# A change to a kernel

A Trainium2 kernel in Tile. Each change is traced through the code before it is run; then its result is given, and at the end why.

## The inputs

From the reference program:

~~~python
D_MODEL = 1024
BATCH = 1
SEQ = 512
DEPTH = 2
CONV_CH = D_MODEL // 4
CONV_WIDTH = 31
MOBA_HEADS = 4
MOBA_HEAD_DIM = D_MODEL // 16
MOBA_WIDTH = MOBA_HEADS * MOBA_HEAD_DIM
MOBA_BLOCK = 256
MOBA_TOPK = 3
MOBA_Q_CHUNK = 64
GLA_HEADS = 4
GLA_WIDTH = D_MODEL // 2
GLA_DV = GLA_WIDTH // GLA_HEADS
GLA_DK = GLA_DV // 2
GLA_GATE_RANK = 16
GLA_TAU = 16.0
GLA_CHUNK = 32
MIX_WIDTH = CONV_CH + MOBA_WIDTH + GLA_WIDTH
D_FF = 2816
FFN_CONV_WIDTH = 3
NORM_EPS = 1e-6
NEG_INF = -1e30
COL_A = 2 * CONV_CH
COL_B = 3 * MOBA_WIDTH
COL_C_Q = GLA_HEADS * GLA_DK
COL_C_K = GLA_HEADS * GLA_DK
COL_C_V = GLA_WIDTH
COL_C_G = GLA_GATE_RANK
COL_C_R = GLA_WIDTH
COL_C = COL_C_Q + COL_C_K + COL_C_V + COL_C_G + COL_C_R
IN_COLS = COL_A + COL_B + COL_C
kernel_name = "hybrid_conformer_moba_gla_convffn"
_drawn_inputs = setup_inputs
def setup_inputs(seed: int = 0) -> dict:
    key = jax.random.key(seed)
    ks = jax.random.split(key, 20)
    f32 = jnp.float32
    n = lambda k, shape, s: jax.random.normal(k, shape, f32) * s
    return {
        "x": n(ks[0], (BATCH, SEQ, D_MODEL), 1.0),
        "norm_mix_g": 1.0 + n(ks[1], (DEPTH, D_MODEL), 0.05),
        "w_in": n(ks[2], (DEPTH, D_MODEL, IN_COLS), D_MODEL ** -0.5),
        "conv_w": n(ks[3], (DEPTH, CONV_WIDTH, CONV_CH), CONV_WIDTH ** -0.5),
        "conv_b": n(ks[4], (DEPTH, CONV_CH), 0.02),
        "conv_ln_g": 1.0 + n(ks[5], (DEPTH, CONV_CH), 0.05),
        "conv_ln_b": n(ks[6], (DEPTH, CONV_CH), 0.02),
        "moba_out_g": 1.0 + n(ks[7], (DEPTH, MOBA_WIDTH), 0.05),
        "gla_gate_w": n(ks[8], (DEPTH, GLA_GATE_RANK, GLA_HEADS * GLA_DK), GLA_GATE_RANK ** -0.5),
        "gla_gate_b": n(ks[9], (DEPTH, GLA_HEADS * GLA_DK), 0.1),
        "gla_out_g": 1.0 + n(ks[10], (DEPTH, GLA_WIDTH), 0.05),
        "w_out": n(ks[11], (DEPTH, MIX_WIDTH, D_MODEL), MIX_WIDTH ** -0.5),
        "norm_ffn_g": 1.0 + n(ks[12], (DEPTH, D_MODEL), 0.05),
        "ffn_w_up": n(ks[13], (DEPTH, D_MODEL, 2 * D_FF), D_MODEL ** -0.5),
        "ffn_conv_w": n(ks[14], (DEPTH, FFN_CONV_WIDTH, 2 * D_FF), FFN_CONV_WIDTH ** -0.5),
        "ffn_conv_b": n(ks[15], (DEPTH, 2 * D_FF), 0.02),
        "ffn_w_down": n(ks[16], (DEPTH, D_FF, D_MODEL), D_FF ** -0.5),
        "final_g": 1.0 + n(ks[17], (D_MODEL,), 0.05),
    }
def setup_inputs(seed=0):
    import zlib
    import numpy as np
    out = dict(_drawn_inputs(seed))
    spreads = {}
    factors = {'conv_b': 3.122, 'conv_ln_b': 5.706, 'ffn_conv_b': 2.952}
    for name, (base, spread) in spreads.items():
        noise = np.random.default_rng([zlib.crc32(name.encode()), seed]).standard_normal(out[name].shape)
        drawn = base * np.exp(spread * noise) if base else spread * noise
        out[name] = __import__('jax').numpy.asarray(drawn.astype(out[name].dtype))
    for name, factor in factors.items():
        out[name] = (out[name] * factor).astype(out[name].dtype)
    return out
~~~

## The kernel

This version passes the check below. Parts that the changes do not touch are left out, as marked.

~~~python
from contextlib import ExitStack
import concourse.bass as bass
import concourse.tile as tile
from concourse import mybir
from concourse.masks import make_identity
from concourse._compat import with_exitstack
F32 = mybir.dt.float32
F32R = mybir.dt.float32r
BF16 = mybir.dt.bfloat16
U32 = mybir.dt.uint32
I32 = mybir.dt.int32
AF = mybir.ActivationFunctionType
ALU = mybir.AluOpType
AX = mybir.AxisListType
P = 128
S = 512
NT = S // P
DEPTH = 2
D = 1024
KD = D // P
CW = 31
NH = 4
DFF = 2816
NFF = DFF // P
PARTS = [8, 8, 6]
OFFS = [0, 8, 16]
VBW = 272
WSLOT = 4 * VBW
GW = 3 * P
CHAN = {"av0": 0, "av1": 128, "ag0": 256, "ag1": 384, "bq0": 512, "bq1": 640, "bk0": 768, "bk1": 896,
        "cq0": 1280, "cq1": 1408, "ck0": 1536, "ck1": 1664,
        "r0": 2320, "r1": 2448, "r2": 2576, "r3": 2704}
TOKS = {"vb": VBW}
WIDE = {"v": S}
PLAN = [("av0", "ag0", "av1"), ("ag1",), ("vb",), ("bq0",), ("bk0",), ("bq1",), ("bk1",),
        ("ck0",), ("cq0",), ("ck1",), ("cq1",), ("v",), ("r0",), ("r1",), ("r2",), ("r3",)]
UNITS = [n for p in PLAN for n in p if len(p) == 1 and n in CHAN]
EPS = 1e-6
LN_EPS = 1e-5
NEG = -1e30
TB = 48
NPSM = 3
NPSX = 8 - NPSM
NW = 3
NRAW = 3
WARM = 7
APRIO, GPRIO, CPRIO = 4, 3, 6
VLIM = 2500.0
VLIM2 = 2500.0
NSTEP = 4
SPARE = 4
NHALF = 4
NWB = 5
H = S // 2
PAIRS = [j for j in range(9, 22) if j % 5]
DPER = 2
NRAWJ = 3
Q = 4 * P
C_NM, C_CW, C_CB, C_LG, C_LB, C_MG, C_GB, C_GG, C_NF, C_FW, C_FB = (
    0, 8, 70, 72, 74, 76, 78, 80, 84, 92, 224)
NCOL = 268
def ffn_plan():
    p, due, k = [], [], 0
    for j in range(NRAWJ + 2, NFF):
        if k + 1 < len(PARTS) and j == OFFS[k] + PARTS[k] + 1:
            due += [("down", k, m) for m in range(KD)]
            k += 1
        p += [("pair", j, None)] if j in PAIRS else [("up", 2 * j, None), ("up", 2 * j + 1, None)]
        n = (len(due) if j + 1 == NFF else DPER) if due else 0
        p += due[:n]
        due = due[n:]
    return p
FFN = ffn_plan()
def bc(ap, shape):
    return ap.to_broadcast(shape)
def key(ap):
    return ap.tensor.name if hasattr(ap, "tensor") else ap.name
def pairs(n):
    e = [0] * (n % 2) + list(range(n % 2, n + 1, 2))
    return list(zip(e[:-1], e[1:]))
def free(ap):
    n = 1
    for s in ap.shape[1:]:
        n *= s
    return n
class Clock:
    def __init__(self):
        self.t = {"PE": 0.0, "V": 0.0, "A": 0.0, "G": 0.0, "D": 0.0}
        self.ready, self.last, self.read = {}, {}, {}
    def dma(self, out):
        t = max(self.t["D"], max(self.t["PE"], self.last.get(key(out), 0.0)) + 1600.0)
        t += free(out) * P * 4 / 360.0
        self.t["D"] = t
        self.ready[key(out)] = t + 900.0
    def book(self, eng, cost, outs, ins, lat):
        t = self.t[eng]
        for a in ins:
            t = max(t, self.ready.get(key(a), 0.0))
        for a in outs:
            t = max(t, self.ready.get(key(a), 0.0) - lat)
        t += cost
        self.t[eng] = t
        for a in outs:
            self.ready[key(a)] = t + lat
        if eng != "PE":
            for a in ins:
                self.read[key(a)] = True
        for a in list(ins) + list(outs):
            self.last[key(a)] = max(self.last.get(key(a), 0.0), t)
ACT_SETS = {AF.Exp: "natural_log_exp_and_others", AF.Ln: "natural_log_exp_and_others",
            AF.Silu: "silu_and_others", AF.Sigmoid: "sigmoid_and_others"}
class Eng:
    def __init__(self, name, eng, clock):
        self.n, self.e, self.c, self.set = name, eng, clock, None
    def __getattr__(self, fn):
        real = getattr(self.e, fn)
        def call(*a, **k):
            ap = [x for x in a if hasattr(x, "shape")]
            kp = [v for n, v in k.items() if hasattr(v, "shape") and n not in ("out", "accum_out")]
            outs = [k["out"]] if "out" in k else ap[:1]
            ins = (ap if "out" in k else ap[1:]) + kp
            if k.get("accum_out") is not None:
                outs = outs + [k["accum_out"]]
            o = outs[0]
            n = max([free(o)] + ([free(ins[0])] if fn == "tensor_reduce" else []))
            scal = sum(1 for x in ins if free(x) == 1 and n > 1)
            lat = 130.0
            if self.n == "PE":
                lat = 220.0
                w, mv = (ins[0], ins[1])
                m, nn = free(w), free(mv)
                if fn == "transpose":
                    cost = 109.0
                elif w.dtype == F32:
                    cost = 1.667 * max(nn, m)
                else:
                    cost = max(nn / 2.4, m / 1.2 if w.dtype == F32R else 50.0) + 2.5
            elif self.n == "A":
                lat = 220.0
                cost = 109.0 + 0.803 * n + 93.0 * (scal > 0)
                if fn == "activation":
                    want = ACT_SETS.get(a[2])
                    if want and want != self.set:
                        self.e.preload_act_table_set(want)
                        self.set = want
                        cost += 1283.0
            elif self.n == "V":
                psum = any(bass.MemoryType.PSUM in str(getattr(x, "space", "")) for x in [o] + ins)
                fast = fn in ("tensor_copy", "tensor_scalar", "memset") and not psum
                cost = 66.0 + (0.53 if fast else 1.045) * n + 61.0 * (scal > 0)
            else:
                cost = 100.0 + (2.2 if len(ins) > 1 else 1.8) * n
            self.c.book(self.n, cost, outs, ins, lat)
            return real(*a, **k)
        return call
@with_exitstack
def trunk(ctx, tc, xT, wg, wi, wvb, wc, wo, wug, wuh, wu, ws, wdg, wd, cols, gatew, fing, outT):
    nc = tc.nc
    clk = Clock()
    V, A, G, PE = (Eng("V", nc.vector, clk), Eng("A", nc.scalar, clk),
                   Eng("G", nc.gpsimd, clk), Eng("PE", nc.tensor, clk))
    const = ctx.enter_context(tc.tile_pool(name="const", bufs=1))
    wraw = ctx.enter_context(tc.tile_pool(name="wraw", bufs=NRAW))
    whi_p = ctx.enter_context(tc.tile_pool(name="whi", bufs=NWB))
    wlo_p = ctx.enter_context(tc.tile_pool(name="wlo", bufs=NWB))
    pad = ctx.enter_context(tc.tile_pool(name="pad", bufs=4))
    tmp = ctx.enter_context(tc.tile_pool(name="tmp", bufs=TB))
    mxp = ctx.enter_context(tc.tile_pool(name="mxp", bufs=1))
    small = ctx.enter_context(tc.tile_pool(name="small", bufs=4))
    psm = ctx.enter_context(tc.tile_pool(name="psm", bufs=NPSM, space=bass.MemoryType.PSUM))
    psx = ctx.enter_context(tc.tile_pool(name="psx", bufs=NPSX, space=bass.MemoryType.PSUM))
    ctx.enter_context(tc.manual_schedule())
    def T(dt=F32):
        return tmp.tile([P, S], dt, tag="t", name="t")
    pm_ring, px_live, px_free, lent, hold = [], [], [0.0] * NPSX, set(), set()
    was_read = lambda k: clk.read.get(k) and k not in hold
    def PM():
        if len(pm_ring) >= NPSM:
            old = pm_ring[-NPSM]
            if not was_read(old) and len(px_free) >= SPARE and min(px_free) <= clk.t["PE"]:
                t = PX()
                lent.add(key(t))
                return t
            force(lambda: was_read(old))
        t = psm.tile([P, S], F32, tag="m", name="pm")
        if len(pm_ring) >= NPSM:
            clk.ready[key(t)] = clk.last[pm_ring[-NPSM]] + 150.0
        pm_ring.append(key(t))
        return t
    def PX():
        assert px_free, "no bank"
        px_free.sort()
        t = psx.tile([P, S], F32, tag="x", name="px")
        clk.ready[key(t)] = px_free.pop(0)
        px_live.append(key(t))
        return t
    def fin(t):
        px_live.remove(key(t))
        px_free.append(clk.last[key(t)] + 150.0)
    def sm(w, tag, dt=F32):
        return small.tile([P, w], dt, tag=tag, name=tag)
    jobs = []
    class Job:
        def __init__(self, gen, prio):
            self.gen, self.prio, self.done, self.wait = gen, prio, False, 0.0
            i = 0
            while i < len(jobs) and jobs[i].prio <= prio:
                i += 1
            jobs.insert(i, self)
        def due(self):
            w = self.wait
            if callable(w):
                return w()
            return w
        def step(self):
# ... lines 216 to 225 left out
            for a in y or ():
                if isinstance(a, int):
                    n = a
                else:
                    t = max(t, clk.ready.get(key(a), 0.0))
            if n:
                self.wait = lambda: max(t, sorted(px_free)[n - 1]) if len(px_free) >= n else INF
            else:
                self.wait = t
    def tick():
        for j in list(jobs):
            n = 0
            while not j.done and n < NSTEP:
                now = clk.t["PE"]
                if j.due() > now:
                    break
                if j.prio >= 5 and clk.t["V"] > now + VLIM:
                    break
                if j.prio >= 2 and max(clk.t["V"], clk.t["A"]) > now + VLIM2:
                    break
                j.step()
                n += 1
    def force(cond):
        while not cond():
            ds = [(j.due(), i) for i, j in enumerate(jobs)]
            now = clk.t["PE"]
            ok = [i for d, i in ds if d <= now]
            if ok:
                jobs[ok[0]].step()
            else:
                d, i = min(ds)
                assert d < 1e12, "stuck"
                clk.t["PE"] = d
    INF = 1e15
    pieces = []
    for l in range(DEPTH):
# ... lines 262 to 274 left out
        nu = 2 * NRAWJ - 2
        for what, a, b in FFN:
            if what == "up":
                pieces += [(wu[l, nu], KD * P)]
                nu += 1
            elif what == "pair":
                i = PAIRS.index(a)
                pieces += [(ws[l, i, 0], 2 * Q, "first"), (ws[l, i, 1], 2 * Q, "second")]
            elif what == "down":
                o, n = OFFS[a], PARTS[a]
                pieces += [(wd[l, b, :, o * P:(o + n) * P], n * P)]
        o, n = OFFS[-1], PARTS[-1]
        pieces += [(wdg[l, :, a * GW:b * GW], (b - a) * GW) for a, b in pairs(n)]
        pieces += [(wd[l, m, :, o * P:(o + n) * P], n * P) for m in range(3, KD)]
    st = {"next": 0, "dma": 0, "split": 0, "live": 0, "held": 0, "q": 1}
    raws, loaded = {}, {}
    AHEAD = 2
    def dma_piece():
        i = st["dma"]
        if i < len(pieces):
            st["dma"] += 1
            ap, n = pieces[i][:2]
            raw = wraw.tile([P, WSLOT], F32, tag="w", name="wraw")
# ... lines 298 to 301 left out
            if i == 0:
                load(x_sb[0], xT[:, 0, :])
                nc.sync.dma_start(out=raw[:, cut:n], in_=ap[:, cut:])
            for x in behind.pop(i, ()):
                load(*x)
    def whole(n):
        return (whi_p.tile([P, WSLOT], F32R, tag="w", name="whi")[:, :n],
                wlo_p.tile([P, WSLOT], F32R, tag="w", name="wlo")[:, :n])
    def split_piece():
# ... lines 311 to 329 left out
        def sums():
            yield lambda: max(arrived(), clk.ready[key(raws[i - 1])])
            ra, rb = raws[i - 1], raws[i]
            s1, s3, s4, s2 = ra[:, :Q], ra[:, Q:2 * Q], rb[:, :Q], T()
# ... lines 334 to 344 left out
            dma_piece()
            ready.append(1)
            yield [rb]
            A.activation(hi2[:, Q:], s4, AF.Copy)
            V.tensor_tensor(lo2[:, :Q], s2, hi2.bitcast(F32)[:, :Q], op=ALU.subtract)
            yield [hi2]
            V.tensor_tensor(lo2[:, Q:], s4, hi2.bitcast(F32)[:, Q:], op=ALU.subtract)
            ready.append(2)
            yield lambda: 0.0 if st["q"] else INF
            st["q"] -= 1
            hi3 = whi_p.tile([P, Q], F32R, tag="q", bufs=1, name="qhi")
            lo3 = wlo_p.tile([P, Q], F32R, tag="q", bufs=1, name="qlo")
            A.activation(hi3, rb[:, Q:2 * Q], AF.Copy)
            yield [hi3]
            V.tensor_tensor(lo3, rb[:, Q:2 * Q], hi3.bitcast(F32), op=ALU.subtract)
            q.extend((hi3, lo3))
            del raws[i]
            dma_piece()
        hi, lo = whole(n)
        if kind == "second":
            hi2, lo2 = whole(n)
            q, ready = [], []
            loaded[i] = ((hi, lo), (hi2, lo2), q, ready), Job(sums(), 0)
        else:
            loaded[i] = ((hi, lo),), Job(gen(), 0)
    def ahead():
        while st["split"] < min(len(pieces), st["next"] + AHEAD):
            if st["live"] + (2 if pieces[st["split"]][2:] == ("second",) else 1) > NWB:
                break
            split_piece()
    def done(n):
        st["live"] -= n
        st["held"] -= n
        ahead()
    def get(n=1):
        st["live"] -= st["held"]
        i = st["next"]
        st["next"] += n
        while st["split"] < i + n:
            split_piece()
        ahead()
        r = [loaded.pop(i + j) for j in range(n)]
        force(lambda: all(x[1].done for x in r))
        st["held"] = n
        return [y for x in r for y in x[0]]
    def mm3(ps, lh, ll, rh, rl, start, stop):
        PE.matmul(ps, lh, rh, start=start, stop=False)
        PE.matmul(ps, lh, rl, start=False, stop=False)
        PE.matmul(ps, ll, rh, start=False, stop=stop)
        tick()
    def need(r):
        if not isinstance(r, list):
            return r
        force(lambda: len(r) == 2)
        return r
    def unit(rhs, on_done):
        (hi, lo), = get()
        hi = hi.rearrange("p (k c) -> p k c", c=P)
        lo = lo.rearrange("p (k c) -> p k c", c=P)
        ps = PM()
        K = len(rhs)
        for k in range(K):
            r = need(rhs[k])
            mm3(ps, hi[:, k, :], lo[:, k, :], r[0], r[1], k == 0, k == K - 1)
        post(on_done(ps), ps)
    def group(rhs, on_done):
        K = len(rhs)
        ps = [PM() for _ in range(3)]
        for k0, k1 in pairs(K):
            (hi, lo), = get()
            cs = [[slice((k - k0) * GW + j * P, (k - k0) * GW + (j + 1) * P) for j in range(3)]
                  for k in range(k0, k1)]
            if k0 == 0:
                for k in range(k0, k1):
                    r = need(rhs[k])
                    for i, (w, x) in enumerate(((hi, r[0]), (lo, r[0]), (hi, r[1]))):
                        for j in range(3):
                            PE.matmul(ps[j], w[:, cs[k - k0][j]], x, start=k == 0 and i == 0, stop=False)
                        tick()
                continue
            for j in range(3):
                for k in range(k0, k1):
                    r = need(rhs[k])
                    c = cs[k - k0][j]
                    mm3(ps[j], hi[:, c], lo[:, c], r[0], r[1], False, k == K - 1)
                if k1 == K:
                    post(on_done[j](ps[j]), ps[j])
    def pair_unit(B, on_done):
        (ah, al), = get()
        st["next"] += 1
        i = st["next"] - 1
        while st["split"] < i + 1:
            force(lambda: st["live"] + 2 <= NWB)
            split_piece()
        quads, _ = loaded.pop(i)
        st["held"] += 2
        k4 = lambda t: t.rearrange("p (k c) -> p k c", c=P)
        cut = lambda hl, a: [k4(t[:, a * Q:(a + 1) * Q]) for t in hl]
        ready = lambda n: force(lambda: len(quads[3]) >= n)
        b1, b2 = PM(), PM()
        hold.update((key(b1), key(b2)))
        left, right = slice(0, H), slice(H, S)
        def product(o, w, b, start, stop=False):
            for k in range(KD // 2):
                r = need(b[k])
                for i, (x, y) in enumerate(((w[0], r[0]), (w[0], r[1]), (w[1], r[0]))):
                    PE.matmul(o, x[:, k, :], y, start=start and k + i == 0, stop=stop and k + 1 == KD // 2 and i == 2,
                              skip_group_check=True)
                tick()
        product(b1[:, left], cut((ah, al), 1), B["11"], True)
        ready(1)
        product(b1[:, right], cut(quads[0], 0), B["d"], False)
        product(b2[:, left], cut((ah, al), 0), B["21t"], True)
        done(1)
        t = {}
        j1 = post(on_done(0, b1, b2, t), b1, b2)
        ready(2)
        product(b2[:, right], cut(quads[1], 0), B["t"], False)
        j2 = post(on_done(1, b1, b2, t), b2)
        force(lambda: j1.done)
        force(lambda: len(quads[2]) == 2)
        product(b1[:, left], cut(quads[2], 0), B["21"], False)
        st["q"] += 1
        product(b1[:, right], cut(quads[1], 1), B["22"], False, True)
        done(1)
        force(lambda: j2.done)
        product(b2[:, right], cut(quads[0], 1), B["e"], False, True)
        post(on_done(2, b1, b2, t), b1, b2)
    def unit_tok(lhs, w, on_done):
        ws = get(2)
        hs = [a.rearrange("p (k c) -> p k c", c=w) for a, _ in ws]
        ls = [b.rearrange("p (k c) -> p k c", c=w) for _, b in ws]
        for tb in range(NT):
            ps = PM()
            sl = slice(tb * P, (tb + 1) * P)
            for k in range(KD):
                mm3(ps[:, :w], lhs[k][0][:, sl], lhs[k][1][:, sl], hs[k // 4][:, k % 4, :],
                    ls[k // 4][:, k % 4, :], k == 0, k == KD - 1)
            post(on_done(tb, ps), ps)
    def wide_tok(lhs, on_done):
        force(lambda: px_free)
        spare = PX()
        lent.add(key(spare))
        ps = [PM() for _ in range(NT - 1)] + [spare]
        for k0 in range(0, KD, 2):
            (hi, lo), = get()
            hi = hi.rearrange("p (k c) -> p k c", c=S)
            lo = lo.rearrange("p (k c) -> p k c", c=S)
            for tb in range(NT):
                sl = slice(tb * P, (tb + 1) * P)
                for k in (k0, k0 + 1):
                    r = need(lhs[k])
                    mm3(ps[tb], r[0][:, sl], r[1][:, sl], hi[:, k - k0, :], lo[:, k - k0, :], k == 0, k == KD - 1)
                if k0 + 2 == KD:
                    post(on_done(tb, ps[tb]), ps[tb])
    def back(ps):
        if key(ps) in lent and was_read(key(ps)):
            lent.remove(key(ps))
            fin(ps)
    def post(gen, *ps):
        def g():
            yield list(ps)
            for y in gen:
                for p in ps:
                    back(p)
                yield y
            for p in ps:
                back(p)
        j = Job(g(), 1)
        j.step()
        return j
    x_sb = [const.tile([P, S], F32, name=f"x{m}") for m in range(KD)]
    col_sb = const.tile([P, DEPTH, NCOL], F32, name="col_sb")
    g0_sb = const.tile([P, KD], F32, name="g0_sb")
    nc.scalar.dma_start(out=g0_sb, in_=cols[:, 0, C_NM:C_NM + KD])
    fg_sb = const.tile([P, KD], F32, name="fg_sb")
    gw_sb = T()[:17].rearrange("p (l c) -> p l c", l=DEPTH)
    def load(tile_, ap):
        nc.sync.dma_start(out=tile_, in_=ap)
        clk.dma(tile_)
    behind = {2: [(x_sb[k], xT[:, k, :]) for k in range(4, KD)],
              3: [(col_sb, cols), (gw_sb, gatew), (fg_sb, fing)]}
    dma_piece()
    for k in range(1, 4):
        if k == 2:
            dma_piece()
        load(x_sb[k], xT[:, k, :])
    if NRAW > 2:
        dma_piece()
    ones = const.tile([P, P], F32, name="ones")
    V.memset(ones, 1.0)
    mean_f = const.tile([P, P], F32, name="mean_f")
    V.memset(mean_f, -0.5 / D)
    mean_d = const.tile([P, P], F32R, name="mean_d")
    V.tensor_copy(out=mean_d, in_=mean_f)
    eps_sb = const.tile([P, 2], F32, name="eps_sb")
    V.memset(eps_sb[:, 0:1], EPS)
    V.memset(eps_sb[:, 1:2], LN_EPS)
    mean_c = const.tile([P, 2, P], F32R, name="mean_c")
    V.tensor_scalar(mean_c[:, 0, :], ones, 1.0 / 256, None, op0=ALU.mult)
    V.tensor_scalar(mean_c[:, 1, :], ones, -0.5 / 256, None, op0=ALU.mult)
    zerob = const.tile([P, P], BF16, name="zerob")
    V.memset(zerob, 0.0)
    warm = small.tile([P, 1], F32, tag="warm", name="warm")
    A.activation(warm, ones[:, 0:1], AF.Exp)
    pw = psx.tile([P, S], F32, tag="x", name="pw")
    for _ in range(WARM):
        nc.tensor.matmul(pw, zerob, bc(zerob.unsqueeze(1), [P, NT, P]), start=True, stop=True)
    ident = const.tile([P, P], F32, name="ident")
    nc.gpsimd.memset(ident, 0.0)
    nc.gpsimd.affine_select(out=ident, in_=ident, compare_op=ALU.not_equal, fill=1.0, base=0,
                            pattern=[[-1, P]], channel_multiplier=1)
    identr = const.tile([P, P], F32R, name="identr")
    nc.gpsimd.tensor_copy(out=identr, in_=ident)
    cmaskf = const.tile([P, P], F32, name="cmaskf")
    nc.gpsimd.memset(cmaskf, 0.0)
    nc.gpsimd.affine_select(out=cmaskf, in_=cmaskf, compare_op=ALU.is_ge, fill=NEG, base=0,
                            pattern=[[-1, P]], channel_multiplier=1)
    cmask = const.tile([P, P], F32R, name="cmask")
    nc.gpsimd.tensor_copy(out=cmask, in_=cmaskf)
    sel = const.tile([P, P], F32, name="sel")
# ... lines 566 to 569 left out
    gate_w = const.tile([96, DEPTH, 256], F32R, name="gate_w")
    gate_0 = const.tile([96, S], F32, name="gate_0")
    nc.gpsimd.memset(gate_0, 0.0)
    def gate_weights():
        yield lambda: max(2e4, clk.ready.get(key(gw_sb), INF))
        A.activation(gate_w.rearrange("p l c -> p (l c)"), gate_0, AF.Copy)
        for r in (16, 80):
            nc.gpsimd.affine_select(out=gate_0, in_=gate_0, compare_op=ALU.not_equal, fill=1.0, base=-r,
                                    pattern=[[0, S]], channel_multiplier=1)
        yield [gate_w]
        A.activation(gate_w[0:17], gw_sb, AF.Copy)
        A.activation(gate_w[32:49], gw_sb, AF.Copy)
        yield [gate_w]
        V.tensor_tensor(gate_w[64:81], gw_sb, gate_w.bitcast(F32)[0:17], op=ALU.subtract)
    Job(gate_weights(), 4)
    rst = const.tile([P, S], BF16, name="rst")
    nc.gpsimd.memset(rst, 1.0)
    nc.gpsimd.memset(rst.rearrange("p (c j) -> p c j", j=32)[:, :, 0:1], 0.0)
    def rsqrt_cols(y, v, inv_n, eps):
        w = y.shape[-1]
        u, t = sm(w, "ru"), sm(w, "rt")
        s = y.bitcast(I32)
        V.tensor_scalar(u, v, inv_n, eps, op0=ALU.mult, op1=ALU.add)
        V.tensor_scalar(s, u.bitcast(I32), 1, None, op0=ALU.logical_shift_right)
        V.tensor_scalar(s, s, -1.0, float(0x5F3759DF), op0=ALU.mult, op1=ALU.add)
        V.tensor_scalar(u, u, -0.5, None, op0=ALU.mult)
        for _ in range(3):
            V.tensor_tensor(t, y, y, op=ALU.mult)
            V.tensor_tensor(t, t, u, op=ALU.mult)
            V.scalar_tensor_tensor(y, t, 1.5, y, op0=ALU.add, op1=ALU.mult)
    def row_sums(acc, w, c):
        hi, lo = T(F32R), T(F32R)
        A.activation(hi, acc, AF.Copy)
        yield [hi]
        V.tensor_tensor(lo, acc, hi.bitcast(F32), op=ALU.subtract)
        yield [lo, 1]
        ps = PX()
        PE.matmul(ps, w, hi, start=True, stop=False)
        PE.matmul(ps, w, lo, start=False, stop=True)
        c.append(ps)
    def row_rsqrt(ps, eps_c, eps, out):
        n = free(ps)
        y, t = T(), T()
        y, t = y[:, :n], t[:, :n]
        A.activation(y, ps, AF.Ln, scale=-2.0, bias=eps_c)
        A.activation(y, y, AF.Exp, scale=-0.5)
        A.activation(t, y, AF.Square)
        yield [t]
        V.scalar_tensor_tensor(t, ps, -0.5 * eps, t, op0=ALU.add, op1=ALU.mult)
        V.scalar_tensor_tensor(out, t, 1.5, y, op0=ALU.add, op1=ALU.mult)
    def split_scaled(src, col, r):
        hi, lo = T(F32R), T(F32R)
        A.activation(hi, src, AF.Copy, scale=col)
        V.scalar_tensor_tensor(lo, src, col, hi.bitcast(F32), op0=ALU.mult, op1=ALU.subtract)
        r += [hi, lo]
    def split(src, r):
        hi, lo = T(F32R), T(F32R)
        A.activation(hi, src, AF.Copy)
        V.tensor_tensor(lo, src, hi.bitcast(F32), op=ALU.subtract)
        r += [hi, lo]
    class Norm:
        def __init__(self, cols=True):
            self.acc, self.n, self.cols = None, 0, cols
            self.rb, self.rcol = None, None
        def add(self, chunk):
            sq = T()
            A.activation(sq, chunk, AF.Square)
            if self.acc is None:
                self.acc = sq
            else:
                V.tensor_tensor(self.acc, self.acc, sq, op=ALU.add)
            self.n += 1
            if self.n == KD:
                Job(self.scales(), 1)
        def scales(self):
            yield [self.acc]
            o = []
            yield from row_sums(self.acc, mean_d, o)
            yield [o[0]]
            rb = mxp.tile([P, S], F32, tag="rb", bufs=1, name="rb")
            yield from row_rsqrt(o[0], eps_sb[:, 0:1], EPS, rb)
            fin(o[0])
            self.rb = rb
            if self.cols:
                Job(self.columns(), 5)
        def columns(self):
            r3 = lambda t: t.rearrange("p (t i) -> p t i", i=P)
            yield [self.rb]
            t, rcol = T(), sm(NT, "rcol")
            V.tensor_tensor(r3(t), r3(self.rb), bc(ident.unsqueeze(1), [P, NT, P]), op=ALU.mult)
            V.tensor_reduce(rcol, r3(t), axis=AX.X, op=ALU.add)
            self.rcol = rcol
    def residual_job(m, ps, gcol, norm, r):
        V.tensor_tensor(x_sb[m], ps, x_sb[m], op=ALU.add)
        yield [x_sb[m]]
        if gcol is not None:
            split_scaled(x_sb[m], gcol, r)
        if norm is not None:
            norm.add(x_sb[m])
        return
        yield
    def last_blocks(ks):
        acc = T()
        def full(m):
            def f(ps):
                V.tensor_tensor(x_sb[m], ps, x_sb[m], op=ALU.add)
                yield [x_sb[m]]
                if m == 0:
                    A.activation(acc, x_sb[m], AF.Square)
                else:
                    sq = T()
                    A.activation(sq, x_sb[m], AF.Square)
                    yield [sq]
                    V.tensor_tensor(acc, acc, sq, op=ALU.add)
                A.activation(x_sb[m], x_sb[m], AF.Copy, scale=fg_sb[:, m:m + 1])
# ... lines 685 to 706 left out
        def finish(hs):
            ps = stat[hs.start][:, :H]
            yield [ps]
            rb = T()[:, :H]
            yield from row_rsqrt(ps, eps_sb[:, 0:1], EPS, rb)
            fin(ps)
            Job(output(hs, rb), 7)
        def output(hs, rb):
            yield [rb]
            for a, b in pairs(KD + 1):
                b = min(b, KD)
                ot = T()
                for m in range(a, b):
                    V.tensor_tensor(ot[:, (m - a) * H:(m - a + 1) * H], x_sb[m][:, hs], rb, op=ALU.mult)
                nc.sync.dma_start(out=outT[:, a:b, hs], in_=ot[:, :(b - a) * H].rearrange("p (i t) -> p i t", t=H))
                yield
# ... lines 723 to 726 left out
        K = len(ks)
        for hs in (slice(0, H), slice(H, S)):
            for m in range(KD - NHALF, KD):
                hi, lo = (w.rearrange("p (k c) -> p k c", c=P) for w in ws[m - KD + NHALF])
                ps = PM()
                for k in range(K):
                    r = need(ks[k])
                    mm3(ps[:, :H], hi[:, k, :], lo[:, k, :], r[0][:, hs], r[1][:, hs], k == 0, k == K - 1)
                post(half(m, hs)(ps), ps)
    def conv_module(l, hs, out, silu_ok):
        cw = lambda c, j: col_sb[:, l, C_CW + c * CW + j:C_CW + c * CW + j + 1]
# ... lines 738 to 779 left out
    def attention(l, qT, kT, kl, vb, out, flags):
# ... lines 781 to 783 left out
        def scores(qb, hs):
            n = (qb + 1) * P
            ps = PX()
            for i, h in enumerate(hs):
                o = ps[:, i * n:(i + 1) * n]
                q = qT[h][:, qb * P:n]
                PE.matmul(o, q, kT[h][:, :n], start=True, stop=False, skip_group_check=True)
                PE.matmul(o, q, kl[h][:, :n], start=False, stop=False, skip_group_check=True)
                PE.matmul(o[:, qb * P:n], identr, cmask, start=False, stop=True, skip_group_check=True)
            return ps
        def probs(qb, hs, ps):
            n, m = (qb + 1) * P, len(hs)
            mx = sm(NH, "mx")
            V.tensor_reduce(mx[:, :m], ps[:, :m * n].rearrange("p (h n) -> p h n", n=n), axis=AX.X,
                            op=ALU.max, negate=True)
            pr = T()
            for i, h in enumerate(hs):
                A.activation(pr[:, i * n:(i + 1) * n], ps[:, i * n:(i + 1) * n], AF.Exp, bias=mx[:, i:i + 1],
                             accum_out=rsum[:, qb * NH + h:qb * NH + h + 1])
            fin(ps)
            return pr
        def turn(qb, hs, pr):
            pt = PX()
            for b in range((qb + 1) * len(hs)):
                PE.transpose(pt[:, b * P:(b + 1) * P], pr[:, b * P:(b + 1) * P], ident)
            return pt
        def copy(qb, hs, pt):
            n = (qb + 1) * len(hs) * P
            pT = T()
            A.copy(out=pT[:, :n], in_=pt[:, :n])
            fin(pt)
            return pT
        def values(qb, hs, pT):
# ... lines 817 to 819 left out
            for i, h in enumerate(hs):
                for kb in range(qb + 1):
                    for r in range(0, P, 64):
                        c = (i * (qb + 1) + kb) * P + r
                        PE.matmul(po[g][r:r + 64, (qb % 2) * 256 + h * 64:(qb % 2) * 256 + h * 64 + 64],
                                  pT[:, c:c + 64], vb[:, kb, h * 64:h * 64 + 64],
                                  start=(heads[g] == 0 and i == 0 and kb == 0),
                                  stop=(heads[g] + i + 1 == 2 * NH and kb == qb), skip_group_check=True)
            heads[g] += len(hs)
        v3 = lambda t: t.rearrange("p (h d) -> p h d", d=64)
        yield list(qT) + list(kT) + list(kl) + [vb, 1]
        todo = [(0, (0, 1, 2, 3)), (1, (0, 1)), (1, (2, 3))] + [(qb, (h,)) for qb in (2, 3) for h in range(NH)]
        ended = []
        def worker():
            while todo:
                qb, hs = todo.pop(0)
                yield [1]
                ps = scores(qb, hs)
# ... lines 838 to 846 left out
                if heads[g] == 2 * NH:
                    yield [po[g]]
                    A.copy(out=o_all[g].rearrange("p t c -> p (t c)"), in_=po[g])
                    fin(po[g])
                    ended.append(g)
        for _ in range(NW):
            Job(worker(), APRIO)
        yield lambda: 0.0 if len(ended) == 2 else INF
        flags["att_exp"] = True
        yield [rsum] + o_all
# ... lines 857 to 880 left out
    def gla_gates(l, vb, kT, qT, res, flags, qbd):
# ... lines 882 to 894 left out
        for p in range(2):
# ... lines 896 to 909 left out
            V.tensor_tensor_scan(g, rst, mz, 0.0, op0=ALU.mult, op1=ALU.subtract)
            gs.append(g)
        for p in range(2):
            g = gs[p]
            yield [g, kT[p], qT[p]]
            g4 = g.rearrange("p (c j) -> p c j", j=32)
            gam = small.tile([P, 16], F32, tag="gam", bufs=2, name="gam")
# ... lines 917 to 922 left out
            dec = small.tile([P, NT, 4], F32, tag="dec", bufs=2, name="dec")
# ... lines 924 to 927 left out
            pre = small.tile([P, NT, 4], F32, tag="pre", bufs=2, name="pre")
# ... lines 929 to 933 left out
            yield [qT[p]]
            qbd.append([T().rearrange("p (h c) -> p h c", h=2) for _ in range(2)])
            for b in range(2):
                nc.gpsimd.memset(qbd[p][b], 0.0)
# ... lines 938 to 940 left out
            ka = mxp.tile([P, NT, 5 * P], F32, tag="kall", bufs=2, name="kall")
# ... lines 942 to 956 left out
            for a in range(1, 4):
                V.tensor_tensor(q4(qc, a), q4(qT[p], a), bc(pre[:, :, a - 1:a], [P, NT, 32]), op=ALU.mult)
            res.append((ka, qT[p], qc, pre))
        flags["gla_exp"] = True
    def gla_state(res, v, out):
        for p in range(2):
# ... lines 963 to 991 left out
            fin(ps)
            out.append(s_)
    def gla_scores(p, res, qbd):
        ka = res[p][0]
        pa = [PX(), PX()]
        for a in range(3, -1, -1):
            w = 32 * (a + 1)
            for tb in range(NT):
                b, i = divmod(tb, 2)
                o = pa[b][:w].rearrange("p (h t j) -> p h t j", h=2, t=2)
                PE.matmul(o[:, :, i, a * 32:a * 32 + 32], ka[:, tb, a * P:a * P + w],
                          qbd[p][b][:, :, i * P + a * 32:i * P + a * 32 + 32],
                          start=(i == 0 and a == 3), stop=(i == 1 and a == 0), skip_group_check=True)
        return pa
    def gla_mask(pa, AT):
        for a in range(4):
            w = 32 * (a + 1)
            o = AT[:w, :, :, a * 32:a * 32 + 32]
            V.copy_predicated(o, bc(sel_u[:w, a * 32:a * 32 + 32].unsqueeze(1).unsqueeze(1), [w, 2, 2, 32]),
                              pa[:w].rearrange("p (h t j) -> p h t j", h=2, t=2)[:, :, :, a * 32:a * 32 + 32])
        fin(pa)
    def gla_values(p, b, res, st_, v, AT):
# ... lines 1014 to 1016 left out
        for t in range(2):
            for hh in range(2):
                h = 2 * p + hh
                PE.matmul(o[:, t, hh, :], AT[:, hh, t, :], v[2 * b + t][:, h * P:(h + 1) * P],
                          start=t == 0 and hh == 0, stop=False, skip_group_check=True)
        for t in range(2):
            tb = 2 * b + t
# ... lines 1024 to 1028 left out
    def gla_attn(l, res, st_, v, sr, outs, sr_ok, qbd):
# ... lines 1030 to 1056 left out
        for p in range(2):
            for b in range(2):
                for i in range(4):
                    c = (2 * p + b) * 4 + i
                    V.tensor_scalar(obs[p, b][:, i * P:(i + 1) * P], obs[p, b][:, i * P:(i + 1) * P],
                                    rs[:, c:c + 1], None, op0=ALU.mult)
            for hh in range(2):
                h = 2 * p + hh
# ... lines 1065 to 1079 left out
        def first(m=m):
            yield lambda: clk.ready.get(key(x_sb[m]), INF)
            split_scaled(x_sb[m], g0_sb[:, m:m + 1], xg[m])
            norm.add(x_sb[m])
        Job(first(), 0 if m < 2 else 1)
    for l in range(DEPTH):
        flags = {}
        cnt = {"v": 0, "r": 0, "b": 0, "c": 0, "a": 0, "vb": 0}
        silu_ok = lambda: flags.get("att_exp") and flags.get("gla_exp")
        ya, yb, yc = [[], []], [[], []], [[], [], [], []]
        hs = [pad.tile([P, 30 + S], F32, tag="p", name="hp") for _ in range(2)]
# ... lines 1091 to 1093 left out
        vb = mxp.tile([P, NT, VBW], F32, tag="vb", name="vb")
        ck, cq, v, sr = ([None] * n for n in (2, 2, NT, NH))
        gres, gst, qbd = [], [], []
        rb_due = lambda norm=norm: clk.ready[key(norm.rb)] if norm.rb is not None else INF
        rc_due = lambda norm=norm: clk.ready[key(norm.rcol)] if norm.rcol is not None else INF
        def glu(what, c, norm=norm):
            def g(ps):
                yield rb_due
                if what == "val":
                    V.tensor_tensor(hs[c][:, 30:], ps, norm.rb, op=ALU.mult)
                    cnt["a"] += 1
# ... lines 1105 to 1117 left out
            def g(ps):
                yield rb_due
                q = T()
                V.scalar_tensor_tensor(q, ps, 0.125, norm.rb, op0=ALU.mult, op1=ALU.mult)
                yield [q]
                for hh in range(2):
                    own, oth = (slice(64 * i, 64 * i + 64) for i in (hh, 1 - hh))
                    t = q2[2 * c + hh]
                    A.activation(t[own], q[own], AF.Copy)
                    V.tensor_tensor(t[oth], q[own], t.bitcast(F32)[own], op=ALU.subtract)
                cnt["b"] += 1
            return g
        def att_k(c, norm=norm):
# ... lines 1131 to 1147 left out
            return g
        def chan(dsts, i, scale, what, norm=norm):
            def g(ps):
                yield rb_due
                dst = dsts[i] = T()
                if scale is None:
                    V.tensor_tensor(dst, ps, norm.rb, op=ALU.mult)
                else:
                    V.scalar_tensor_tensor(dst, ps, scale, norm.rb, op0=ALU.mult, op1=ALU.mult)
                cnt[what] += 1
            return g
        def toks(dst, w, what, norm=norm):
            def f(tb, ps):
                yield rc_due
                if dst is v:
                    v[tb] = T()
                A.activation(v[tb] if dst is v else dst[:, tb, :], ps[:, :w], AF.Copy, scale=norm.rcol[:, tb:tb + 1])
                cnt[what] += 1
            return f
        handlers = {}
        for c in range(2):
# ... lines 1169 to 1172 left out
            handlers[f"cq{c}"] = chan(cq, c, 0.125, "c")
            handlers[f"ck{c}"] = chan(ck, c, None, "c")
        handlers["v"] = toks(v, S, "v")
        for h in range(NH):
            handlers[f"r{h}"] = chan(sr, h, None, "r")
        handlers["vb"] = toks(vb, VBW, "vb")
        def att_job():
            yield lambda: 0.0 if cnt["b"] == 4 and cnt["vb"] == NT else INF
            yield from attention(l, q2, k2, kl, vb, yb, flags)
        def gla_job():
            yield lambda: 0.0 if cnt["c"] == 4 and cnt["vb"] == NT else INF
            yield from gla_gates(l, vb, ck, cq, gres, flags, qbd)
            yield lambda: 0.0 if cnt["v"] == NT else INF
            yield from gla_state(gres, v, gst)
            yield from gla_attn(l, gres, gst, v, sr, yc, lambda: flags.get("silu_r"), qbd)
        def conv_job():
            yield lambda: 0.0 if cnt["a"] == 6 else INF
            yield from conv_module(l, hs, ya, silu_ok)
        def silu_job():
            yield lambda: 0.0 if cnt["r"] == NH and silu_ok() else INF
            for tb in range(NT):
                A.activation(sr[tb], sr[tb], AF.Silu)
                yield
            flags["silu_r"] = True
        for job, prio in ((att_job, APRIO), (gla_job, GPRIO), (conv_job, CPRIO), (silu_job, 3)):
            Job(job(), prio)
        for names in PLAN:
            if len(names) == 3:
                group(xg, [handlers[n] for n in names])
            elif names[0] in TOKS:
# ... lines 1203 to 1209 left out
        for part, ys in ((0, ya + yb), (1, yc)):
            for mp in range(4):
# ... lines 1212 to 1220 left out
                for mm in range(2):
                    m = 2 * mp + mm
                    if part:
                        gcol = col_sb[:, l, C_NF + m:C_NF + m + 1]
                        post(residual_job(m, pp[mm], gcol, norm2, xg2[m]), pp[mm])
                    else:
                        post(residual_job(m, pp[mm], None, None, None), pp[mm])
        xg, norm = xg2, norm2
        nnorm = Norm()
        nxg = [[] for _ in range(KD)]
        gT_ = [[] for _ in range(NFF)]
        conv_out = {}
        pads = {"n": 4}
        def take_pad():
            pads["n"] -= 1
            u = pad.tile([P, 30 + S], F32, tag="p", name="u")
            nc.gpsimd.memset(u[:, 0:2], 0.0)
            return u
        def ffn_block(half, j, raw, norm=norm):
            def g(ps):
                if raw:
                    yield lambda: clk.ready[key(norm.rb)] if norm.rb is not None else INF
                yield lambda: 0.0 if pads["n"] else INF
                u = take_pad()
                if raw:
                    V.tensor_tensor(u[:, 2:2 + S], ps, norm.rb, op=ALU.mult)
                else:
                    A.copy(out=u[:, 2:2 + S], in_=ps)
                yield from taps(half, j, u)
            return g
        def taps(half, j, u):
                cj = half * NFF + j
                fw = lambda w: col_sb[:, l, C_FW + w * 44 + cj:C_FW + w * 44 + cj + 1]
                t = T()
# ... lines 1255 to 1265 left out
                if (1 - half, j) in conv_out:
                    a, b = conv_out.pop((0, j)), conv_out.pop((1, j))
                    yield [a, b]
                    V.tensor_tensor(a, a, b, op=ALU.mult)
# ... lines 1270 to 1275 left out
        def ffn_pair(j):
            def g(step, b1, b2, t):
                if step == 0:
                    t["s"] = T()
                    A.copy(out=t["s"], in_=b1)
                    t["w"] = T()
                    return
                s, w = t["s"], t["w"]
                yield [s]
                if step == 1:
                    V.tensor_tensor(w[:, :H], b2[:, H:], s[:, :H], op=ALU.add)
                    return
                V.tensor_tensor(w[:, H:], b2[:, H:], s[:, :H], op=ALU.add)
                yield lambda: 0.0 if pads["n"] > 1 else INF
                us = [take_pad(), take_pad()]
                A.copy(out=us[0][:, 2:2 + H], in_=b1[:, :H])
                V.tensor_tensor(us[0][:, 2 + H:2 + S], w[:, :H], b1[:, H:], op=ALU.add)
                hold.discard(key(b1))
                yield [w]
                V.tensor_tensor(us[1][:, 2:2 + H], b2[:, :H], w[:, H:], op=ALU.subtract)
                hold.discard(key(b2))
                V.scalar_tensor_tensor(us[1][:, 2 + H:2 + S], w[:, H:], -1.0, s[:, H:], op0=ALU.mult,
                                       op1=ALU.subtract)
# ... lines 1299 to 1303 left out
        B = {n: [[] for _ in range(KD // 2)] for n in ("11", "d", "21t", "t", "21", "22", "e")}
        def operand(norm=norm):
            yield lambda: clk.ready[key(norm.rb)] if norm.rb is not None else INF
            rb = norm.rb
            whole = []
            for i in range(KD):
# ... lines 1310 to 1313 left out
                split(a, xn[i])
                whole.append(a)
                yield
            Job(operand_sums(whole), 2)
        def operand_sums(whole):
            more, nk = [], [2]
            for k in range(KD // 2):
# ... lines 1321 to 1331 left out
                for src, names in ((d, ("d", "e")), (e, ("21t", "t"))):
                    if len(more) < 2:
                        if nk[0]:
                            nk[0] -= 1
                            t5 = mxp.tile([P, 5, S], F32R, tag="kall", bufs=2, name="bop")
                            more += [t5[:, i, :] for i in range(5)]
                        else:
                            more += [T(F32R) for _ in range(2)]
                    hi, lo = more.pop(0), more.pop(0)
                    A.activation(hi, src, AF.Copy)
                    yield [hi]
# ... lines 1343 to 1346 left out
        Job(operand(), 0)
        order = [(h, j) for j in range(NFF) for h in range(2)]
        group(xg, [ffn_block(*order[i], True) for i in range(3)])
        for i in range(3, 2 * NRAWJ):
            unit(xg, ffn_block(*order[i], True))
        xg = None
        group(xn, [ffn_block(*order[2 * NRAWJ + i], False) for i in range(3)])
        unit(xn, ffn_block(*order[2 * NRAWJ + 3], False))
        last = len(PARTS) - 1
        def res(pi, m):
            def f(ps):
                if pi == last:
                    gcol = col_sb[:, l + 1, C_NM + m:C_NM + m + 1] if l + 1 < DEPTH else None
                    return residual_job(m, ps, gcol, nnorm, nxg[m])
                return residual_job(m, ps, None, None, None)
            return f
        ks = lambda pi: gT_[OFFS[pi]:OFFS[pi] + PARTS[pi]]
        for what, i, m in FFN:
            if what == "up":
                unit(xn, ffn_block(*order[i], False))
            elif what == "pair":
                pair_unit(B, ffn_pair(i))
            else:
# ... lines 1370 to 1378 left out
def _layout(x, norm_mix_g, w_in, conv_w, conv_b, conv_ln_g, conv_ln_b, moba_out_g,
# ... lines 1380 to 1382 left out
    L = DEPTH
    c = np.ascontiguousarray
    def kpart(w):
        return w.reshape(L, w.shape[1] // P, P, w.shape[2]).transpose(0, 2, 1, 3)
    def trio(w):
        return w.reshape(L, P, 4, 2 * GW).transpose(0, 2, 1, 3)
# ... lines 1389 to 1397 left out
    wo = np.concatenate([ok[:, :, 4 * i:4 * i + 4, 256 * m:256 * m + 256].reshape(L, 1, P, -1)
                         for i in range(2) for m in range(4)], axis=1)
    uk = kpart(ffn_w_up).reshape(L, P, KD, 2, NFF, P).transpose(0, 1, 2, 4, 3, 5)
    uk = uk.reshape(L, P, KD, 2 * NFF, P)
    wug = trio(uk[:, :, :, :3].reshape(L, P, KD, GW))
    wuh = trio(uk[:, :, :, 2 * NRAWJ:2 * NRAWJ + 3].reshape(L, P, KD, GW))
    ord_ = [c for j in range(NFF) if j not in PAIRS for c in (2 * j, 2 * j + 1)][3:]
    del ord_[2 * NRAWJ - 3:2 * NRAWJ]
    wu = uk[:, :, :, ord_].transpose(0, 3, 1, 2, 4).reshape(L, len(ord_), P, KD * P)
    q = uk.reshape(L, P, 2, KD // 2, NFF, 2, P)[:, :, :, :, PAIRS].transpose(0, 4, 5, 2, 1, 3, 6)
    q = q.reshape(L, len(PAIRS), 2, 2, P, Q)
    ws = np.stack([np.concatenate([q[:, :, 1, 1], q[:, :, 0, 0]], axis=-1),
                   np.concatenate([q[:, :, 1, 0], q[:, :, 0, 1]], axis=-1)], axis=2)
    dk = kpart(ffn_w_down)
    wdg = dk[:, :, OFFS[-1]:, :GW].reshape(L, P, PARTS[-1] * GW)
    wd = dk.reshape(L, P, NFF, KD, P).transpose(0, 3, 1, 2, 4).reshape(L, KD, P, NFF * P)
    colize = lambda v: v.reshape(L, -1, P).transpose(2, 0, 1)
    cols = np.concatenate([
# ... lines 1416 to 1418 left out
        colize(gla_gate_b), colize(gla_out_g), colize(norm_ffn_g),
        ffn_conv_w.reshape(L, 3, 2 * NFF, P).transpose(3, 0, 1, 2).reshape(P, L, 6 * NFF),
        colize(ffn_conv_b)], axis=2)
    xT = x[0].T.reshape(KD, P, S).transpose(1, 0, 2)
    fing = final_g.reshape(KD, P).T
    gatew = np.concatenate([gla_gate_w.transpose(1, 0, 2), gla_gate_b[None]], axis=0)
    return [c(a) for a in (xT, wg, wi, wvb, wc, wo, wug, wuh, wu, ws, wdg, wd, cols, gatew, fing)]
def kernel(**inputs):
# ... lines 1427 to 1433 left out
    for i, a in enumerate(ins):
        arrays[f"in_{i}_dram"] = a
        args.append(nc.dram_tensor(f"in_{i}_dram", a.shape, mybir.dt.from_np(a.dtype), kind="ExternalInput").ap())
    args.append(nc.dram_tensor("out_0_dram", (P, KD, S), F32, kind="ExternalOutput").ap())
# ... lines 1438 to 1443 left out
~~~

## The check

Each version is built for the chip and then run in the instruction-level simulator with its race detector on. The run must end, and the outputs must be finite and agree with the reference within bounds. A version can fail by a data race, a semaphore race, a deadlock, NaN or inf, wrong values, a read of memory that it has not written, or a refusal by the build. The simulator fills memory that was never written with NaN and refuses most reads of bytes that still belong to an earlier tile. Tile gives a tile its slot at its first write; tiles of one tag take their slots in the order in which the code first writes them, while other ready work may be reordered; a deadlock over slots is found when the kernel is built.

## Change 1, to the kernel above

~~~diff
--- before.py
+++ after.py
@@ -52,25 +52,32 @@
 NHALF = 4
 NWB = 5
 H = S // 2
-PAIRS = [j for j in range(9, 22) if j % 5]
-DPER = 2
+LAG0, FIRST, LEAD, BACK = 12.0, 7, 3.0, 12
+C_PAIR, C_UP, C_DOWN = 3.0, -4.0, -3.5
 NRAWJ = 3
 Q = 4 * P
 C_NM, C_CW, C_CB, C_LG, C_LB, C_MG, C_GB, C_GG, C_NF, C_FW, C_FB = (
     0, 8, 70, 72, 74, 76, 78, 80, 84, 92, 224)
 NCOL = 268
 def ffn_plan():
-    p, due, k = [], [], 0
+    p, due, k, lag = [], [], 0, LAG0
     for j in range(NRAWJ + 2, NFF):
-        if k + 1 < len(PARTS) and j == OFFS[k] + PARTS[k] + 1:
+        if k + 1 < len(PARTS) and j >= OFFS[k] + PARTS[k] + 1:
             due += [("down", k, m) for m in range(KD)]
             k += 1
-        p += [("pair", j, None)] if j in PAIRS else [("up", 2 * j, None), ("up", 2 * j + 1, None)]
-        n = (len(due) if j + 1 == NFF else DPER) if due else 0
-        p += due[:n]
-        due = due[n:]
+        if j >= FIRST and lag < LEAD:
+            p.append(("pair", j, None))
+            lag += C_PAIR
+        else:
+            p += [("up", 2 * j, None), ("up", 2 * j + 1, None)]
+            lag += C_UP
+        lag = max(lag, 0.0)
+        while due and (lag > LEAD or len(due) > BACK or j + 1 == NFF):
+            p.append(due.pop(0))
+            lag = max(lag + C_DOWN, 0.0)
     return p
 FFN = ffn_plan()
+PAIRS = [j for what, j, _ in FFN if what == "pair"]
 def bc(ap, shape):
     return ap.to_broadcast(shape)
 def key(ap):
~~~

### Trace

1. Diff by hunk.
 - Constants: `PAIRS` and `DPER` go. `LAG0, FIRST, LEAD, BACK = 12.0, 7, 3.0, 12` and the three `C_` costs come in.
 - `ffn_plan`: the choice between "pair" and "up", and the place of each "down", now follow a running `lag`. This changes the order of weight pieces, the PSUM use per step, and how long the `gT_` tiles (pool `tmp`, tag "t", `bufs=TB`, TB = 48) stay live.
 - `PAIRS` is now derived from `FFN` after it is built. `_layout` reads it (`ord_`, `q`, `ws`), and so does the `pieces` loop (`PAIRS.index(a)`).

2. The new plan by hand, with j from `NRAWJ + 2` = 5 to 21.
 - j=5: lag 12, j < 7, so up; lag 8.
 - j=6: up; lag 4.
 - j=7: j >= 7 but 4 < 3 is false, so up; lag 0.
 - j=8: 0 < 3, so pair; lag 3.
 - j=9: `j >= OFFS[0] + PARTS[0] + 1` = 9, so due gets 8 downs of part 0 and k=1. 3 < 3 is false, so up; lag -1, clamped to 0. The while tests `lag > LEAD` (0 > 3, no), `len(due) > BACK` (8 > 12, no) and j+1 == 22 (no). Nothing is popped.
 - j=10: pair, lag 3; 3 > 3 is false, nothing popped.
 - j=11 up, 12 pair, 13 up, 14 pair, 15 up, 16 pair: the lag alternates 0 and 3 and nothing is popped.
 - j=17: the threshold 8+8+1 = 17 adds 8 downs of part 1, so due holds 16 and k=2. Lag is 3, so up; lag 0. 16 > 12 pops four: ("down",0,0) to ("down",0,3). Due is 12.
 - j=18: pair, lag 3, 12 > 12 false. j=19: up. j=20: pair.
 - j=21: up, then `j + 1 == NFF` pops all 12: part 0 with m=4..7, then part 1 with m=0..7.
 So the pairs are 8, 10, 12, 14, 16, 18, 20, and the last reader of part 0 comes after j=21.

3. Does the derived `PAIRS` keep host layout and piece order in step? `ord_` lists the channels of j not in PAIRS, drops the first 3, then deletes indices 3 to 5 (channels 6, 7, 8, which are in `wuh`). It starts 3, 4, 5, 9, 10, 11. The pieces start at `nu = 2 * NRAWJ - 2` = 4, which is channel 10, and the first FFN entry is ("up", 10). Each later "up" takes the next entry while pair channels are absent from both lists. `PAIRS.index(a)` is increasing. `PAIRS` is defined at module level before `_layout` or `trunk` runs. The layout agrees.

4. Is the first pair at j=8 too early for its operands? `product` calls `need(b[k])`, which forces jobs until both entries exist. `pair_unit` forces `st["live"] + 2 <= NWB` before splitting the second piece. It takes two PMs, as it did. The bop tiles in tag "kall" wait for the GLA `ka` tiles, whose readers were issued earlier. Nothing is missing here.

5. Do the downs read `gT_` that exists? `ks(0)` = gT_[0:8], produced by j <= 7, before j=17. `ks(1)` = gT_[8:16], before j=21. `PARTS[2]` = 6 is handled by the code after the loop. The dependencies are satisfied in data terms.

6. How many tag "t" slots must be live at once? `T()` is `tmp.tile([P, S], dt, tag="t")`, with 48 slots of 2 KiB. A slot returns only after the last reader of its tile.
 - `xn[i]`: `split(a, xn[i])` takes `hi, lo = T(F32R), T(F32R)` for KD = 8 chunks, 16 slots. Every `unit(xn, ...)` reads all of them, up to j=21.
 - Operand sums: the loop visits two sources for each of four k and takes `hi, lo` from `more`; that is 16 tiles, of which `nk` = 2 bop tiles supply 10. The other 6 come from `T(F32R)` and stay until the last pair, j=20.
 - `gT_[j]`: `need` wants a list of two, used as r[0] and r[1] against hi and lo weights. That is two [P, S] tiles per j. The exact lines that fill it are left out (in `taps`).

7. The old plan as a check of this count. Part 0 downs became due at j=9, two per j, ending after j=12. At that point gT_ for 0..12 is at most 26 slots, and 26 + 16 + 6 = 48. Scratch fits because the last taps trail behind. Part 1 came due at j=17 and ended after j=20: j=8..20 is again 13 entries, 26 slots. TB = 48 is exactly the size the old plan needs, which supports two "t" slots per j.

8. The new plan with the same count.
 - After j=12: 13 entries, 26 slots, with no down issued; 48 are taken.
 - j=13 needs `t = T()` in `taps` twice and then hi and lo: demand is beyond 48 and no earlier tile can be released, since the first down comes after j=17 and the last reader of part 0 after j=21.
 - By j=16: 17 entries, 34 slots; 34 + 16 = 50 exceeds 48 even without the 6 spilled operands. By j=20: 42 + 16 = 58.

9. Could the unseen lines put `gT_` in another pool? Holding 44 tiles would take 88 KiB. The printed allocations already include tmp 96, weight hi and lo 42.5 plus 4, wraw about 12.75, kall 20, x_sb 16 and pad about 8.5 KiB, so about 200 KiB of the roughly 208 KiB usable per partition that the Trainium skill gives on its SBUF page, before the remaining constants. No such space exists, so most of `gT_` must be in tag "t".

10. What does running out do? The first write of a new `T()` on A or V waits for a slot. A `gT_` slot frees only when PE finishes a later down. PE reaches that down only after the "up" and pair matmuls of j=13 to 21, whose PSUM banks must be evacuated by A and V. Those engines sit, in their own order under `manual_schedule`, behind the write that waits for the slot. This is a cycle. `Clock` and `force` do not model tag "t" slots, so tracing in Python passes without the "stuck" assert and the cycle is met when slots are assigned.

11. Remaining places: `hold`, `fin` and `back` are untouched. The trailing "up" at j=21 followed by 12 downs uses the ordinary PM ring. `pads` is taken one or two at a time as before. No unordered access appears.

12. Weighing: layout, operands and piece order agree. The deferral of part 0's downs beyond j=17 keeps more "t" tiles live than 48 on every schedule, since the order of issue is fixed by the plan. The forecast is a slot deadlock found at the build. The residual doubt is the hidden filling of `gT_`.

Verdict before the run: it deadlocks (chance of passing: 8 in 100).

### Result

The version deadlocked.

~~~text
DeadlockException: Deadlock detected!
Tile u_3754 (needed by I-3755, InstMemset from kernel.py::1244) is waiting for a slot of tag 'p' of pool 'pad' (bufs=4); all of that tag's slots are held by u_3532, u_3534, u_3581, u_3630.
Tile t_3502 (needed by I-3513, InstTensorTensor from kernel.py::161) is waiting for a slot of tag 't' (without tag= or offset=, a tile's tag is its name) of pool 'tmp' (bufs=48); all of that tag's slots are held by t_2296, t_2297, t_2335, t_2336, t_2384, t_2385, t_2433, t_2434, t_2442, t_2443, t_2481, t_2482, t_2509, t_2510, t_2523, t_2524, t_2549, t_2550, t_2574, t_2575, t_2581, t_2582, t_2685, t_2686, t_2736, t_2737, t_2797, t_2798, t_2841, t_2842, t_2871, t_2872, t_2886, t_2887, t_2915, t_2916, t_3060, t_3061, t_3150, t_3151, t_3279, t_3280, t_3362, t_3372, t_3373, t_3466, t_3468, t_3501.
Tile wraw_3616 (needed by I-3617, InstDMACopy from kernel.py::306) is waiting for a slot of tag 'w' of pool 'wraw' (bufs=3); all of that tag's slots are held by wraw_3421, wraw_3452, wraw_3473.
Tile pm_3574 (needed by I-3575, InstMatmult from kernel.py::161) is waiting for a slot of tag 'm' of pool 'psm' (bufs=3); all of that tag's slots are held by pm_3402, pm_3403, pm_3525.
If the tiles on a line above must be live at the same time, raise bufs= for their tag or give some of them another tag.
  line 1445, in kernel: with tile.TileContext(nc) as tc:
~~~

## Trying a fix

Step 8 found this fault: the 48 slots of tag 't' in pool 'tmp' are all held while t_3502 waits, as part 0's last downs stay queued. The waits of u_3754, wraw_3616 and pm_3574 likely follow. A repair must bound how long each part's downs wait.

~~~diff
--- before.py
+++ after.py
@@ -53,5 +53,5 @@
 NWB = 5
 H = S // 2
-LAG0, FIRST, LEAD, BACK = 12.0, 7, 3.0, 12
+LAG0, FIRST, LEAD, DPER = 12.0, 7, 3.0, 3
 C_PAIR, C_UP, C_DOWN = 3.0, -4.0, -3.5
 NRAWJ = 3
@@ -61,8 +61,9 @@
 NCOL = 268
 def ffn_plan():
-    p, due, k, lag = [], [], 0, LAG0
+    p, due, k, lag, back = [], [], 0, LAG0, 0
     for j in range(NRAWJ + 2, NFF):
         if k + 1 < len(PARTS) and j >= OFFS[k] + PARTS[k] + 1:
             due += [("down", k, m) for m in range(KD)]
+            back = KD
             k += 1
         if j >= FIRST and lag < LEAD:
@@ -73,5 +74,6 @@
             lag += C_UP
         lag = max(lag, 0.0)
-        while due and (lag > LEAD or len(due) > BACK or j + 1 == NFF):
+        back -= DPER
+        while due and (lag > LEAD or len(due) > back or j + 1 == NFF):
             p.append(due.pop(0))
             lag = max(lag + C_DOWN, 0.0)
~~~

Downs now leave 3, 3 and 2 after j=9, 10, 11 and again after j=17, 18, 19, so at most 12 blocks of `gT_` are live: 24 + 16 + 6 = 46 of 48 slots, one block below the passing plan. Pairs become 8, 10, 11, 12, 14, 16, 18, 19, 20, and layout follows them. The risks are scratch at the early pair j=8 and the three downs in a row, both sharing rings with trailing taps; the likely margin outweighs them. Chance of passing: 82 in 100.

The patched version passed the check.

The run confirms that this plan gets its slots at the build and keeps the outputs within bounds; it was not run on a chip. The patch cures the fault for the check. The forecast's 46 slots leave out scratch, and the split of the slots rests on left-out lines of `taps`. The `lag` choice of pairs stays; the backlog of up to 12 downs is given up. No hunk was tested alone.

## Why change 1 failed

The rule comes from the message and the code: a slot returns only after its tile's last reader, and `manual_schedule` keeps each engine's order. A consumer placed later in the plan therefore holds its producer's slots for longer. Before the change, `n = (len(due) if j + 1 == NFF else DPER) if due else 0` protected these lines: it spread part 0's downs over j=9 to 12 and part 1's over j=17 to 20.

On a chip. The build stops while the instructions are being ordered, so no program exists and nothing reaches a chip.

The trace in hindsight. Steps 2, 6 and 8 decided it. Recounted, the plan, the 16 `xn` slots, the 6 spilled slots and the first down after j=17 all hold.

Step 8 is likely false in place: "j=13 needs `t = T()` in `taps` twice and then hi and lo". The held list has 22 adjacent-number pairs and four singles. If eleven of the pairs are `gT_`, the stop comes at j=11's `lo`, and "After j=12: 13 entries, 26 slots" is never reached.

Step 7's "exactly the size the old plan needs" was a guess; its 48 leaves nothing for scratch, and the trailing order is not printed. Two `gT_` slots per j rested on left-out lines of `taps`; the paired numbers in the message support it. Step 10's cycle through the banks agrees with pm_3574. The patched version keeps `LAG0`, `LEAD` and the three `C_` costs and passed, so choosing the pairs by `lag` was not in itself the fault. The long wait of the downs was: `BACK` = 12 is more than the 8 downs of one part, so it forces none of part 0's out until part 1's are added at j=17.

To carry over. When a plan moves consumers later under a fixed issue order, list each producer tile's last reader and count live slots of its tag at every step, scratch included; a cost model that tracks only engines and PSUM banks does not bound that count.
